# A change to a kernel

A Trainium2 kernel in raw Bass. Each change is traced through the code before it is run; then its result is given, and at the end why.

## The inputs

From the reference program:

~~~python
D_MODEL = 1024
BATCH = 1
SEQ = 256
DEPTH = 2
HEAD_DIM = 64
MOBA_HEADS = D_MODEL // (2 * HEAD_DIM)
MOBA_BLOCK = 256
MOBA_TOPK = 3
NSA_HEADS = D_MODEL // (2 * HEAD_DIM)
NSA_KV_GROUPS = 2
NSA_HEADS_PER_GROUP = NSA_HEADS // NSA_KV_GROUPS
NSA_CMP_BLOCK = 32
NSA_CMP_STRIDE = 16
NSA_CMP_HIDDEN = 256
NSA_SLC_BLOCK = 64
NSA_TOPN = 16
NSA_WINDOW = 512
NSA_FORCE_SCORE = 1e6
FOX_HEADS = D_MODEL // HEAD_DIM
D_FF = 4 * D_MODEL
REL_BUCKETS = 32
REL_MAX_DISTANCE = 1024
QUERY_BLOCK = 128
SEQ_ALIGN = MOBA_BLOCK
RMS_EPS = 1e-5
NEG_INF = -1e30
MOBA_W = MOBA_HEADS * HEAD_DIM
NSA_W = NSA_HEADS * HEAD_DIM
NSA_KV_W = NSA_KV_GROUPS * HEAD_DIM
EVEN_SPLITS = (MOBA_W, MOBA_W, MOBA_W, NSA_W) + (NSA_KV_W,) * 6 + (3 * NSA_HEADS,)
EVEN_IN = sum(EVEN_SPLITS)
FOX_W = FOX_HEADS * HEAD_DIM
ODD_SPLITS = (FOX_W, FOX_W, FOX_W, FOX_HEADS)
ODD_IN = sum(ODD_SPLITS)
N_BIAS_HEADS = MOBA_HEADS + NSA_HEADS
DEPTH_2 = 1
ATTN_HEADS = 8
ATTN_QK_DIM = 32
Q_BLOCK = 128
def setup_inputs(seed=0):
    out = dict(first_inputs(seed))
    for name, value in second_inputs(seed + 1).items():
        if name != "x":
            out[name + "_2"] = value
    return out
def setup_inputs(seed=0):
    import zlib
    import numpy as np
    out = dict(_drawn_inputs(seed))
    spreads = {}
    factors = {'mix_norm': 3.726,
     'cmp_pos_k': 7.781,
     'lambda_q1_2': 8.0,
     'lambda_k1_2': 8.0,
     'lambda_q2_2': 3.782,
     'lambda_k2_2': 34.928,
     'attn_subln_g_2': 2.985,
     'conv_b_2': 3.722,
     'ffn2_post_g_2': 3.587}
    for name, (base, spread) in spreads.items():
        noise = np.random.default_rng([zlib.crc32(name.encode()), seed]).standard_normal(out[name].shape)
        drawn = base * np.exp(spread * noise) if base else spread * noise
        out[name] = __import__('jax').numpy.asarray(drawn.astype(out[name].dtype))
    for name, factor in factors.items():
        out[name] = (out[name] * factor).astype(out[name].dtype)
    return out
~~~

## The kernel

This version passes the check below. Parts that the changes do not touch are left out, as marked.

~~~python
from contextlib import ExitStack
from itertools import groupby
import numpy as np
import concourse.bass as bass
from concourse import mybir
F32 = mybir.dt.float32
F32R = mybir.dt.float32r
BF16 = mybir.dt.bfloat16
ALU = mybir.AluOpType
ACT = mybir.ActivationFunctionType
AX = mybir.AxisListType.X
NEG = -1e30
D = 1024
KT = 8
T = 256
FF = 32
F2 = 22
# ... lines 18 to 23 stand in the diff
    chunks = []
    def cols(name, layer, ntiles, ks, per):
        pieces = []
        for runs in ntiles:
            for k in ks:
                pieces.append([(name, layer, k * 128, c, w) for c, w in runs])
        for i in range(0, len(pieces), per):
            chunks.append([p for q in pieces[i:i + per] for p in q])
    def toks(name, layer, c, w, ks, per):
        for i in range(0, len(ks), per):
            chunks.append([(name, layer, k * 128, c, w) for k in ks[i:i + per]])
    def tiles(c, n):
        return [[(c + 128 * i, 128)] for i in range(n)]
# ... lines 37 to 39 left out
    first = chunks[0]
# ... lines 41 to 46 left out
    for half in range(2):
# ... lines 48 to 62 left out
    def ffn(p):
        pieces = []
        for j in range(F2):
            for name in (p + "_w_gate_2", p + "_w_up_2"):
# ... lines 67 to 73 stand in the diff
    toks("w_in_2", 0, 4096, 16, k8, 8)
    cols("w_in_2", 0, tiles(0, 8), k8, 16)
    toks("w_in_2", 0, 1024, 512, k8, 4)
    half = [("w_out_2", 0, k * 128, n * 128, 128) for k in MIXK for n in range(4)]
# ... lines 78 to 82 left out
def pack(inputs):
    out = []
    for chunk in plan():
        parts = []
# ... lines 87 to 92 left out
        out.append(np.ascontiguousarray(np.concatenate(parts, axis=1)).reshape(-1))
# ... lines 94 to 102 left out
def constants():
# ... lines 104 to 118 left out
    put("ndist", np.concatenate([diag, -(d + 128), diag], axis=1))
    put("valid", np.stack([(i >= 31) * 1.0, np.ones(128)], axis=1))
    dist = 255 - np.arange(512)
    bucket = np.where(dist < 0, 32, sum((dist >= b).astype(int) for b in BOUNDS))
# ... lines 123 to 129 stand in the diff
_at = 0
for _n, _w in VECS:
    VEC_AT[_n] = (_at, _w)
    _at += _w
NVEC = _at
def vectors(inputs):
    def col(a):
        return np.ascontiguousarray(np.asarray(a).reshape(-1, 128).T)
    def row(a):
        return np.broadcast_to(np.asarray(a).reshape(1, -1), (128, np.asarray(a).size))
# ... lines 140 to 142 left out
    conv = np.concatenate([col(inputs["conv_w_2"][0][w])[:, :, None] for w in range(4)], axis=2).reshape(128, 48)
    parts = {
        "mix0": col(inputs["mix_norm"][0]), "mix1": col(inputs["mix_norm"][1]),
        "mlp0": col(inputs["mlp_norm"][0]), "mlp1": col(inputs["mlp_norm"][1]),
# ... lines 147 to 153 stand in the diff
        "ssmg": col(inputs["ssm_norm_g_2"]),
        "bf": row(inputs["odd_b_forget"]), "dtb": row(inputs["dt_bias_2"]), "alog": row(inputs["a_log_2"]),
        "lam": row(np.concatenate([np.asarray(inputs[f"lambda_{n}_2"]).reshape(-1) for n in ("q1", "q2", "k1", "k2")])),
        "posk": col(inputs["cmp_pos_k"][0]), "posv": col(inputs["cmp_pos_v"][0]),
        "w2k": np.concatenate([inputs["cmp_k_w2"][0][:128], inputs["cmp_k_w2"][0][128:]], axis=1),
# ... lines 159 to 165 stand in the diff
class Eng:
    def __init__(self, g, step):
        self.g, self.step, self.n, self.met = g, step, 0, {}
    def wait_ge(self, sem, value):
        if self.met.get(sem.name, 0) < value:
            self.met[sem.name] = value
            self.g.wait_ge(sem, value)
    def wait(self, token):
        if token:
            self.wait_ge(*token)
    def link(self, ins):
        ins.then_inc(self.step, 1)
        self.n += 1
    def settle(self):
        if self.n:
            self.wait_ge(self.step, self.n)
class Gemm:
    def __init__(self, name, kind, nt, nk, per, drain, kmajor=0, after=2, fixed=(), wide=False):
        self.name, self.kind, self.nt, self.nk, self.per = name, kind, nt, nk, per
        self.drain, self.kmajor, self.after, self.fixed = drain, kmajor, after, fixed
        self.blocks, self.events = [], []
        self.bank, self.free, self.end, self.out, self.lows = {}, {}, {}, {}, {}
        self.lowered = name in ("up0", "up1", "gate1", "gate2")
        order = []
        if kind == "cols":
            n0 = 0
            if per == 2 * nk:
                n0 = kmajor or 2
                order += [(n, k, n // 2, 2 * k + n if name == "r" else n % 2 * nk + k) for k in range(nk) for n in range(n0)]
            elif kmajor:
                n0 = kmajor
                order += [(n, k, (k * n0 + n) // per, (k * n0 + n) % per) for k in range(nk) for n in range(n0)]
            elif per == nk:
                order += [(n, k, n, k) for n in range(2) for k in range(nk - 1)]
                order += [(n, nk - 1, n, nk - 1) for n in range(2)]
                n0 = 2
# ... lines 202 to 205 left out
            shared = kmajor if wide else 6 if drain == "pg" else nt
# ... lines 207 to 218 left out
        return next((u for u, tiles in enumerate(self.tiles) if n in tiles), 0)
# ... lines 220 to 223 left out
def gemms():
    return [
# ... lines 226 to 252 left out
        Gemm("xt0", "small", 1, 0, 0, "ev_dve"), Gemm("xt1", "small", 1, 0, 0, "ev_dve"),
        Gemm("xt2", "small", 1, 0, 0, "ev_dve"), Gemm("xt3", "small", 1, 0, 0, "ev_dve"),
        Gemm("cb0", "small", 1, 0, 0, "ev_act"), Gemm("cb1", "small", 1, 0, 0, "ev_act"),
        Gemm("mv", "toks", 512, 8, 4, "ev_act"),
# ... lines 257 to 263 stand in the diff
    drained = {"ev_dve": 0, "ev_act": 0, "h_eo": 0, "h_oo": 0, "pg": 0}
    last = {}
    for G in products:
# ... lines 267 to 270 left out
        for p in range(len(G.tiles)):
# ... lines 272 to 274 left out
            drained[G.drain] += len(G.tiles[p]) if G.drain == "pg" else 1
# ... lines 276 to 285 left out
        for i, (n, k, c, at) in enumerate(G.order):
            left_chunk[c], left_pair[pair(n)] = i, i
        seen = set()
        G.first = chunk
        for i, (n, k, c, at) in enumerate(G.order):
            fresh = c not in seen
# ... lines 292 to 294 left out
            signals = left_chunk[c] == i or left_pair[pair(n)] == i
# ... lines 296 to 304 left out
        at = G.events.index(early[-1])
        late = G.events[at + 1:]
        G.events = [x for x in G.events[:at] if x not in early]
# ... lines 308 to 310 left out
    return [e for _, e in ends]
def stream_no(c, at=0):
# ... lines 313 to 319 stand in the diff
    chunks = plan()
    widths = [sum(p[4] for p in c) for c in chunks]
    starts = np.concatenate([[0], np.cumsum([128 * w for w in widths])]).tolist()
    ctx = ExitStack()
    with ctx:
        S = {n: ctx.enter_context(nc.semaphore("s_" + n)) for n in SEMS}
        products = gemms()
        G = {p.name: p for p in products}
# ... lines 328 to 335 left out
        def place(name, n, dt=F32, at=None):
            size = n * (2 if dt == BF16 else 4)
            if at is None:
                o = top[0]
                top[0] += (size + 31) // 32 * 32
                assert top[0] <= nc.sbuf_usable_end, (name, top[0])
            else:
                o = at[0]
                at[0] += (size + 31) // 32 * 32
                assert at[0] <= at[1], (name, at)
            return nc.alloc_sbuf_tensor_at(name, [128, n], dt, offset=o)
# ... lines 347 to 349 left out
        H = place("h", KT * T)
        x_at = top[0]
        XB = place("xb", 2 * KT * T, F32R)
        XH, XL = XB[:, 0:KT * T], XB[:, KT * T:2 * KT * T]
        ah_at = top[0]
        al_at = ah_at + 4 * FF * T
        AB = place("ab", 2 * FF * T, F32R)
        AH, AL = AB[:, 0:FF * T], AB[:, FF * T:2 * FF * T]
# ... lines 358 to 361 left out
        V = place("vecs", NVEC)
# ... lines 363 to 372 left out
        NM = place("nm", 16)
        SM = place("sm", 16)
        RS = place("rs", 16)
        EPS = place("eps", 2)
# ... lines 377 to 384 left out
        PT = [place(f"pt{i}", 384) for i in range(3)]
        TF = [place(f"tf{i}", 512, at=f_at) for i in range(4)]
        SG = [place(f"sg{i}", T, at=f_at) for i in range(2)]
        TMP = [place(f"tmp{i}", 512) for i in range(2)]
        def mid():
            return [top[0], nc.sbuf_usable_end]
        def over(hi):
            return [ah_at + 1024 * hi, ah_at + 1024 * FF], [al_at + 1024 * hi, al_at + 1024 * FF]
        ra, rl, m = *over(KT), mid()
# ... lines 394 to 409 left out
        ra, rl, m = *over(KT + 4), mid()
        o_q = place("o_q", 8 * T, at=ra)
        o_k = place("o_k", 8 * T, at=rl)
        o_v = [place("o_v0", D, at=ra), place("o_v1", D, at=rl)]
# ... lines 414 to 416 left out
        (ra, rl), m = over(12), mid()
        ra = [ra[0], ah_at + 1024 * (F2 + 2)]
        U = place("m_u", 12 * 259, at=rl)
        m_k = place("m_k", 4 * T, at=rl)
# ... lines 421 to 426 stand in the diff
        m_d = [place(f"m_d{i}", 512, at=xs_at) for i in range(2)]
        m_xdt = [place(f"m_xdt{i}", D, at=[o + 8192, o + 12288]) for i, o in enumerate((ah_at, al_at))]
        m_eb = [place(f"m_eb{i}", 384, at=[o, o + 1536]) for i, o in
                enumerate((ah_at + 1024, ah_at + 2560, al_at + 1024, al_at + 2560))]
        DT, ADT, NA = CQ[:, 0:32], CQ[:, 32:64], CQ[:, 64:96]
# ... lines 432 to 437 stand in the diff
            return C[:, o:o + w]
        def v_(name, i=0, n=None):
            o, w = VEC_AT[name]
            return V[:, o + i:o + i + (w - i if n is None else n)]
# ... lines 442 to 447 left out
        def tile(k):
            return slice(k * T, k * T + T)
# ... lines 450 to 473 left out
        def hi_to(e, c):
            while e.split < min(c + 1, len(chunks)):
# ... lines 476 to 479 left out
                if i >= HLN:
                    e.wait_ge(S["gemm"], end_of[i - HLN])
# ... lines 482 to 508 left out
        def sp_gemm(e, p):
            for kind, i in p.events:
                if kind == "chunk":
                    fetch_to(e, i + 2)
        def act_gemm(e, p, after=None, drain=None, ahead=2, first=None):
            for kind, i in p.events:
                if kind == "chunk":
                    hi_to(e, min(i + 2, p.first + p.chunks - 1 + ahead))
                    if first and i == p.first:
                        first(e)
                elif kind == "after":
                    if after:
                        after(e)
                elif drain:
                    drain(e, i)
        def dve_gemm(e, p, behind, after=None, drain=None, ahead=2, first=None, between=None, tight=0):
            for kind, i in p.events:
                if kind == "chunk":
                    lo_to(e, min(i + 2 - behind, p.first + p.chunks - 1 + ahead))
                    if first and i == p.first:
                        first(e)
                    if between and i > p.first:
                        between(e, i - p.first)
                elif kind == "after":
                    if after:
                        lo_to(e, i + 2 - tight)
                        after(e)
                elif drain:
                    drain(e, i)
        def pe_chunk(e, c, at=0):
            e.wait_ge(S["lo"], stream_no(c, at))
            return WH[c % HLN], WL[c % HLN]
        def pe_cols(e, p, ks, xb, ready, after=None, part=slice(None)):
            x2 = xb[:, :].rearrange("p (a t) -> p a t", a=2)
            xh, xl = x2[:, 0, :], x2[:, 1, :]
            special = p.kmajor or (2 if p.per in (p.nk, 2 * p.nk) else 0)
            done = 0
            def wide(n, k, c, at):
                if k == 0:
                    e.wait(p.free[p.unit(n)])
                e.wait_ge(S["hi"], stream_no(c, at))
                ready(e, ks[k])
                e.g.matmul(two(PS[p.bank[p.unit(n)]][:, :]), WH[c % HLN][:, at * 128:at * 128 + 128],
                           x2[:, :, tile(ks[k])], start=k == 0, stop=False, skip_group_check=True)
            def narrow(n, k, c, at):
                e.wait_ge(S["lo"], stream_no(c, at))
                return e.g.matmul(PS[p.bank[p.unit(n)]][:, 256:512], WL[c % HLN][:, at * 128:at * 128 + 128],
                                  xh[:, tile(ks[k])], start=False, stop=k == p.nk - 1, skip_group_check=True)
            def threefold(n, k, c, at):
                if k == 0:
                    e.wait(p.free[p.unit(n)])
                o = PS[p.bank[p.unit(n)]][:, 256 * (n % 2):256 * (n % 2) + 256]
                wh, wl = pe_chunk(e, c, at)
                ready(e, ks[k])
                sl, cs = slice(at * 128, at * 128 + 128), tile(ks[k])
                pair = n < special
                start = k == 0 and (n % 2 == 0 or not pair)
                e.g.matmul(o, wh[:, sl], xh[:, cs], start=start, stop=False, skip_group_check=pair)
                e.g.matmul(o, wh[:, sl], xl[:, cs], start=False, stop=False, skip_group_check=pair)
                return e.g.matmul(o, wl[:, sl], xh[:, cs], start=False, stop=k == p.nk - 1, skip_group_check=pair)
            for (c, split), blocks in groupby(p.blocks[part], lambda block: (block[2], p.split(block[0]))):
                blocks = list(blocks)
                if split:
                    for n, k, _, at, _, _ in blocks:
                        wide(n, k, c, at)
                for n, k, _, at, _, signals in blocks:
                    ins = (narrow if split else threefold)(n, k, c, at)
                    if signals:
                        ins.then_inc(S["gemm"], 1)
                    if k == p.nk - 1:
                        done += 1
                        if after and done == p.after:
                            after(e)
        def pe_toks(e, p, ready, part=slice(None)):
            w = p.nt
            for _, k, c, at, fresh, signals in p.blocks[part]:
                wh, wl = pe_chunk(e, c, at)
# ... lines 586 to 597 left out
        def pe_narrow(e, p, ready, after=None):
# ... lines 599 to 612 left out
        def x_ready(n):
            def ready(e, k):
                e.wait_ge(S["xl"], x_no(n, k))
            return ready
# ... lines 617 to 650 left out
        def pe_finish(n, free, toks=True):
            def f(e):
                for t in free:
                    e.wait(t)
                e.wait_ge(S["d_c"], 16)
                if n > 4:
                    e.wait_ge(S["ysum"], n - 4)
                else:
                    e.wait_ge(S["acc"], acc_no(n, KT - 1, sums_of(n) - 1))
                o = PS[MISC]
                ins = e.g.matmul(o[:, 0:T], c_("ones1024"), ACC[:, :], start=True, stop=True)
                if sums_of(n) == 2:
                    ins = e.g.matmul(o[:, T:2 * T], c_("ones1024"), ACC2[:, :], start=True, stop=True)
                else:
                    for tb in range(2 if toks else 1):
                        ins = e.g.matmul(o[:, T + tb:T + tb + 1], ACC[:, tb * 128:tb * 128 + 128],
                                         c_("ones1024")[:, 0:1], start=True, stop=True)
                ins.then_inc(S["nrm"], 1)
            return f
# ... lines 670 to 673 left out
        def rsqrt_sums(e, w, eps, no):
            e.wait_ge(S["eps"], 1)
            e.g.activation(RB[:, 0:w], PS[MISC][:, 0:w], ACT.Ln,
                           bias=EPS[:, 0:1] if eps == 1e-5 else EPS[:, 1:2]).then_inc(S["rl"], 1)
# ... lines 678 to 681 left out
        def rsqrt_dve(e, a, b, o, factor=1.0):
            e.link(e.g.tensor_tensor(b, o, o, ALU.mult))
            e.settle()
            e.link(e.g.scalar_tensor_tensor(out=b, in0=b, scalar=-0.5 * factor, in1=a, op0=ALU.mult, op1=ALU.mult))
            e.settle()
            return e.g.scalar_tensor_tensor(out=o, in0=b, scalar=1.5 * factor, in1=o, op0=ALU.add, op1=ALU.mult)
        def norm_width(n, toks):
            return T + 2 if toks else T
        def dve_finish(n, eps, toks=True, then=None):
# ... lines 691 to 701 left out
        def act_finish(n, eps, toks=True):
# ... lines 703 to 713 left out
        def dve_to(p, dst, n, by=None):
            def drain(e, u):
                tiles = p.tiles[u]
# ... lines 717 to 736 left out
        def act_toks(p, dst, lo, n):
            def drain(e, tb):
                e.wait_ge(*p.end[tb])
                e.wait_ge(S["r"], n + 1)
                e.g.activation(dst[tb][:, lo:lo + p.nt], PS[p.bank[tb]][:, 0:p.nt], ACT.Copy,
                               scale=rt(tb)).then_inc(S["ev_act"], 1)
            return drain
        class Attention:
# ... lines 745 to 749 left out
            def pv(self, i):
# ... lines 751 to 769 left out
        def act_exp_biased(e, A, i):
# ... lines 771 to 773 left out
            e.g.activation(p[:, 128:384], p[:, 128:384], ACT.Exp, scale=-1.0, bias=nm(i)[:, 1:2],
                           accum_out=sm(i)[:, 1:2]).then_inc(S["ex"], 1)
# ... lines 776 to 783 left out
        def act_turned(e, A, q):
            j = A.pv(q)
            e.wait_ge(S["tp"], j + 1)
            if j >= 3:
                e.wait_ge(S["pv"], j - 3 + 1)
            e.g.activation(PT[j % 3][:, :], PS[A.turn_bank(q)][:, 0:384], ACT.Copy).then_inc(S["pt"], 1)
# ... lines 790 to 800 left out
        def dve_turned(e, A, q):
            j = A.pv(q)
            e.wait_ge(S["tp"], j + 1)
            if j >= 3:
                e.wait_ge(S["pv"], j - 3 + 1)
# ... lines 806 to 809 left out
        def pool_weigh(e, A, q, no, gate=None):
# ... lines 811 to 815 left out
        def act_out(e, dst, src, pv, base):
            e.wait_ge(S["pv"], pv)
            e.g.activation(AH[:, tile(dst)], src, ACT.Copy).then_inc(S["oh"], 1)
        def dve_out(e, dst, src, base):
            e.wait_ge(S["oh"], base + 1)
            e.g.tensor_tensor(AL[:, tile(dst)], src, f32(AH[:, tile(dst)]), ALU.subtract).then_inc(S["ol"], 1)
# ... lines 822 to 825 left out
        def sp_begin(e):
# ... lines 827 to 829 left out
            for i, s in enumerate(halves):
                e.g.dma_start(RAW[1][:, s], w1[:, s]).then_inc(S[f"v{i}"], 16)
# ... lines 832 to 838 stand in the diff
            e.split = 2
            for k in range(KT):
                if k % 2 == 0:
                    s = quarters[k // 2]
                    e.wait_ge(S[f"q{k // 2}"], 16)
                    e.g.activation(WH[0][:, s], RAW[0][:, s], ACT.Copy).then_inc(S["hi"], 1)
# ... lines 845 to 849 left out
            for i, s in enumerate(halves):
                e.wait_ge(S[f"v{i}"], 16)
                e.g.activation(WH[1][:, s], RAW[1][:, s], ACT.Copy).then_inc(S["hi"], 1)
# ... lines 853 to 865 left out
        def pool_begin(e):
# ... lines 867 to 873 left out
                ins = e.g.tensor_scalar(slopeb[:, h * 128:h * 128 + 128], c_("ident"), 2.0 ** -(h + 1), 0.0, ALU.mult,
                                        ALU.add)
# ... lines 876 to 880 left out
            e.wait_ge(S["d_v"], 16)
            e.g.tensor_tensor(g12[:, :], v_("final"), v_("f1pre"), ALU.mult).then_inc(S["const"], 1)
# ... lines 883 to 923 left out
        def act_even(e):
# ... lines 925 to 941 left out
            row = TMP[1][0:16, 0:384]
# ... lines 943 to 1017 left out
                e.g.tensor_copy(TMP[1][0:16, 0:384], PS[3][0:16, 0:384]).then_inc(S["row"], 1)
# ... lines 1019 to 1094 left out
                    e.g.tensor_copy(e_ptc[1][:, :], PS[0][:, 256:512]).then_inc(S["ptc"], 1)
# ... lines 1096 to 1248 left out
            def ready(e, k):
                e.wait_ge(S["ol"], base + k + 1)
# ... lines 1251 to 1343 left out
            def ready(e, k):
                e.wait_ge(S["al"], a_no(l, k // 2))
# ... lines 1346 to 1462 left out
        def pe_odd(e):
# ... lines 1464 to 1476 left out
            for i in range(A.n + 4):
# ... lines 1478 to 1481 left out
                if 0 <= i - 3 < A.n:
                    if i - 3 < 2:
                        e.wait(G["odd"].free.get(A.turn_bank(i - 3)))
                    pe_turn(e, A, i - 3)
                q = i - 5
                if i % 2 and 0 <= q < A.n:
                    d = q // 2
                    b = d % 2
                    if d < 2:
                        e.wait(G["odd"].free.get(b))
                    else:
                        e.wait_ge(S["ol"], 8 + d - 2 + 1)
# ... lines 1494 to 1497 left out
                    for s, v, c in ((slice(0, 256), 0, slice(0, 256)), (slice(128, 256), 1, slice(256, 384))):
                        for x in range(2):
                            ins = e.g.matmul(PS[b][64 * x:64 * x + 64, s], o_v[v][:, 64 * (q + x):64 * (q + x) + 64],
                                             pts[x][:, c], start=v == 0, stop=v == 1)
                            if v:
                                ins.then_inc(S["pv"], 1)
                pe_begun(e, G["oo"], 8, {14: (0, 1), 16: (2, 3), 18: (4, 5)}.get(i, ()))
            pe_cols(e, G["oo"], range(8), AB, o_ready(8), part=slice(12, None))
        def pe_odd_scores(e, h):
# ... lines 1507 to 1512 left out
            if h == 2:
                e.wait(G["odd"].free.get(2))
# ... lines 1515 to 1522 left out
            for x in range(2):
                for at in (0, 256):
                    ins = e.g.matmul(ps[x][:, at:at + 128], identb[:, :], maskqb[:, :], start=False, stop=at == 256,
# ... lines 1526 to 1533 stand in the diff
            return f - 1 if f == 1 else 2
        def act_ffn(e, f):
            p, n = G[f"gate{f}"], 4 if f == 1 else 6
            def turn(j):
                e.wait_ge(S["gp"], f_no(f, j))
                e.g.activation(AH[:, tile(j)], TF[j % 4][:, 0:T], ACT.Copy).then_inc(S["fah"], 1)
            def silu(j):
# ... lines 1541 to 1543 left out
                e.g.activation(SG[j % 2][:, :], TF[j % 4][:, 0:T], ACT.Silu).then_inc(S["gs"], 1)
            def drain(e, u):
                i = p.tiles[u][-1]
                j = i // 2
                if p.split(i):
                    if j >= 4:
                        e.wait_ge(S["fal"], f_no(f, j - 4))
                    act_low(e, p, u, TF[j % 4][:, i % 2 * T:i % 2 * T + T])
                if j and p.tiles[u][0] % 2 == 0:
# ... lines 1553 to 1558 stand in the diff
            def rest(e):
                turn(F2 - 2)
                turn(F2 - 1)
            def combined(e):
                e.wait_ge(S["ra"], 1)
                rsqrt_act(e, RT[:, 0:T], RB[:, 0:T]).then_inc(S["ry"], 1)
# ... lines 1565 to 1578 stand in the diff
                e.wait_ge(S["fah"], f_no(f, j))
                e.g.tensor_tensor(AL[:, tile(j)], TF[j % 4][:, 0:T], f32(AH[:, tile(j)]), ALU.subtract).then_inc(S["fal"], 1)
            def drain(e, u):
# ... lines 1582 to 1592 left out
                else:
                    src = PS[p.bank[u]][:, :]
                    e.wait_ge(*p.end[u])
# ... lines 1596 to 1603 left out
                if f == 1 and 0 <= k < KT:
                    if k == 0:
                        e.settle()
                        e.wait_ge(S["sq"], sq_no(4, KT - 1, 1))
                    e.g.scalar_tensor_tensor(out=H[:, tile(k)], in0=H[:, tile(k)], scalar=v_("final", k, 1), in1=RB2[:, :],
                                             op0=ALU.mult, op1=ALU.mult).then_inc(S["y1"], 1)
            def rest(e):
                turn(F2 - 2)
                turn(F2 - 1)
            if f == 1:
                def after(e):
                    o = PS[MISC]
                    e.wait_ge(S["nrm"], 5)
# ... lines 1617 to 1619 left out
                    e.g.tensor_scalar(TMP[0][:, 0:T], o[:, 0:T], 1e-5, None, ALU.add).then_inc(S["ra2"], 1)
                    e.settle()
                    a, b = RT[:, 0:T], RT[:, T + 2:2 * T + 2]
                    e.g.tensor_scalar(a, SQ[:, 0:T], 0.0, None, ALU.add).then_inc(S["ra"], 1)
                    e.wait_ge(S["ry"], 5)
                    rsqrt_dve(e, a, b, RB[:, 0:T]).then_inc(S["r"], 1)
# ... lines 1626 to 1643 stand in the diff
                e.wait_ge(S["psa"], 3 * at + pair + 1)
                if pair:
                    e.settle()
                    e.link(e.g.tensor_tensor(ACC[:, :], ACC[:, :], q[:, 0:T], ALU.add))
                    e.settle()
                    e.g.tensor_tensor(ACC[:, :], ACC[:, :], q[:, T:2 * T], ALU.add).then_inc(S["psb"], 1)
                    e.wait_ge(S["psb"], 3 * at + pair + 1)
                else:
                    e.g.tensor_tensor(ACC[:, :], q[:, 0:T], q[:, T:2 * T], ALU.add).then_inc(S["psb"], 1)
# ... lines 1653 to 1665 stand in the diff
                e.wait_ge(*p.end[pair])
                ps = PS[p.bank[pair]]
                if pair < 3:
                    if pair == 2:
                        e.wait_ge(S["psb"], 3 * at + 1)
                    e.g.activation(TMP[pair % 2][:, :], ps[:, :], ACT.Square).then_inc(S["psa"], 1)
                else:
                    x = slice(0, T) if pair == 3 else slice(T, 2 * T)
                    e.g.activation(SQ[:, x], ps[:, x], ACT.Square).then_inc(S["pss"], 1)
            act_gemm(e, p, drain=squares, first=first)
            e.wait_ge(S["pmm"], at + 1)
            rsqrt_sums(e, T, 1e-6, ln_no(at=at)).then_inc(S["py"], 1)
        def act_new_tiles(e, at, n):
            for k in range(KT):
                e.wait(post_token(at, k))
                act_split(e, n, k)
            for pair in range(4):
                s = slice(pair * 512, pair * 512 + 512)
# ... lines 1684 to 1690 stand in the diff
                                         op1=ALU.mult).then_inc(S["pg"], 1)
            def add(k):
                e.wait_ge(S["pg"], KT * at + k + 1)
                e.g.tensor_tensor(H[:, tile(k)], H[:, tile(k)], Y[:, tile(k)], ALU.add).then_inc(S["pn_v"], 1)
            e.wait_ge(S["rl"], ln_no(at=at))
            e.link(e.g.tensor_scalar(a, PS[MISC][:, 0:T], 1e-6, None, ALU.add))
# ... lines 1697 to 1708 stand in the diff
            for k in range(1, KT):
                if k + 1 < KT:
                    scale(k + 1)
                add(k)
                dve_split(e, 5 + at, k - 1)
            dve_split(e, 5 + at, KT - 1)
            e.wait_ge(S["ysq"], 4 * at + 4)
            e.link(e.g.tensor_tensor(Y[:, 0:1024], Y[:, 0:1024], Y[:, 1024:2048], ALU.add))
            e.settle()
            e.link(e.g.tensor_tensor(Y[:, 0:512], Y[:, 0:512], Y[:, 512:1024], ALU.add))
            e.settle()
            e.g.tensor_tensor(ACC[:, :], Y[:, 0:256], Y[:, 256:512], ALU.add).then_inc(S["ysum"], 1)
        def pe_post(e, p, at, free):
            o = PS[MISC]
            for t in free:
                e.wait(t)
            e.wait_ge(S["psq"], at + 1)
# ... lines 1726 to 1733 stand in the diff
            o = PS[to.bank[0]]
            e.wait(to.free[0])
# ... lines 1736 to 1746 stand in the diff
        ROUNDS = 13
        MIXED = MIXK
        NORMS = [("grp", 0), ("sub", 0), ("sub", 1), ("grp", 1), ("sub", 2), ("sub", 3)]
# ... lines 1750 to 1765 left out
        def act_mixer(e):
            def silu_u(pair):
                for f in (2 * pair, 2 * pair + 1):
                    e.wait_ge(S["cvd"], f + 1)
                    e.g.activation(uv[:, f, 3:259], TF[f % 4][:, 0:T], ACT.Silu).then_inc(S["cts"], 1)
            def drain_u(e, slot):
# ... lines 1772 to 1774 left out
                if 0 <= pair < 6:
                    e.wait(G["mu"].out[pair])
                    e.wait_ge(S["zero"], 3)
                    for f in (2 * pair, 2 * pair + 1):
                        if f >= 4:
                            e.wait_ge(S["cts"], f - 4 + 1)
                        e.g.activation(TF[f % 4][:, 0:T], uv[:, f, 0:T], ACT.Identity, scale=v_("convw", 4 * f, 1),
                                       bias=v_("convb", f, 1)).then_inc(S["cva"], 1)
# ... lines 1783 to 1793 left out
            def act_decay(e, p):
                for x in range(2):
# ... lines 1796 to 1801 left out
                    e.g.activation(m[:, 256:384], PS[DB[x]][:, 256:384], ACT.Exp,
                                   bias=NA[:, 16 + h:17 + h]).then_inc(S["sx"], 1)
# ... lines 1804 to 1831 left out
            for i in range(ROUNDS):
                for j in (2 * i, 2 * i + 1):
                    if j < A.n:
# ... lines 1835 to 1839 left out
                        e.g.activation(p[:, 128:384], PS[b][:, 128:384], ACT.Exp, bias=nm(j)[:, 1:2],
                                       accum_out=sm(j)[:, 1:2]).then_inc(S["ex"], 1)
# ... lines 1842 to 1862 left out
                    e.g.activation(m_oa[:, tile(s)], PS[OB][:, 0:256], ACT.Copy).then_inc(S["oa"], 1)
# ... lines 1864 to 1911 left out
                        ins = e.g.tensor_scalar(d, c_("ident"), rs(2 * i)[:, tb:tb + 1], 1.0, ALU.mult, ALU.mult)
# ... lines 1913 to 1930 left out
                        ins = e.g.scalar_tensor_tensor(out=c, in0=uv[:, f, w:w + T], scalar=v_("convw", 4 * f + w, 1), in1=c,
                                                       op0=ALU.mult, op1=ALU.add)
# ... lines 1933 to 1993 left out
            e.link(e.g.tensor_scalar(SMALL[:, 180:181], v_("subln"), 1.0 - LAMBDA_INIT, None, ALU.mult))
# ... lines 1995 to 2118 left out
            def ready(e, k):
                e.wait_ge(S["ml"], mixed_no(k))
# ... lines 2121 to 2240 left out
        def _(g):
# ... lines 2242 to 2252 left out
        def _(g):
# ... lines 2254 to 2265 left out
        def _(g):
# ... lines 2267 to 2276 left out
        def _(g):
# ... lines 2278 to 2287 left out
        def _(g):
# ... lines 2289 to 2296 left out
def kernel(**inputs):
    import concourse.bacc as bacc
    from concourse.bass_utils import run_bass_kernel_spmd as run
    ins = {k: np.asarray(v) for k, v in inputs.items()}
# ... lines 2301 to 2303 left out
    aps = {n: nc.dram_tensor(n, a.shape, F32, kind="ExternalInput").ap() for n, a in arrays.items()}
    scratch = nc.dram_tensor("scratch", (16, 16 * 385), F32, kind="Internal").ap()
# ... lines 2306 to 2310 stand in the diff
~~~

## The check

Each version is built for the chip and then run in the instruction-level simulator with its race detector on. The run must end, and the outputs must be finite and agree with the reference within bounds. A version can fail by a data race, a semaphore race, a deadlock, NaN or inf, wrong values, a read of memory that it has not written, or a refusal by the build. The simulator fills memory that was never written with NaN and refuses most reads of bytes that still belong to an earlier tile.

## Change 1, to the kernel above

~~~diff
--- before.py
+++ after.py
@@ -18,6 +18,7 @@
 RAWN = 3
 HLN = 3
 CH = 2048
+TURNS = (13, 21, 29, 37)
 MIXK = [4, 5, 6, 7, 0, 1, 8, 9, 2, 10, 11, 3]
 BOUNDS = [1, 2, 3, 4, 5, 6, 7, 8, 9, 10, 11, 12, 13, 14, 15, 16, 21, 27, 35, 46, 59, 77, 99, 128, 166, 216]
 def plan():
@@ -67,7 +68,11 @@
                 pieces += [(name, 0, k * 128, j * 128, 128) for k in k8]
         for i in range(0, len(pieces), 16):
             chunks.append(pieces[i:i + 16])
-        cols(p + "_w_down_2", 0, tiles(0, 8), range(F2), 11)
+        if p == "ffn1":
+            cols(p + "_w_down_2", 0, tiles(0, 8), range(F2), 11)
+        else:
+            toks(p + "_w_down_2", 0, 0, 512, range(F2), 4)
+            toks(p + "_w_down_2", 0, 512, 512, range(F2), 4)
     ffn("ffn1")
     cols("w_in_2", 0, tiles(2560, 12), k8, 16)
     cols("w_in_2", 0, tiles(1536, 8), k8, 16)
@@ -123,7 +128,7 @@
     put("onehot", (np.arange(33)[:, None] == bucket[None, :]) * 1.0)
     return c
 VECS = [("mix0", 8), ("mix1", 8), ("mlp0", 8), ("mlp1", 8), ("final", 8), ("f1pre", 8), ("f1post", 8),
-        ("mixpre", 8), ("mixpost", 8), ("f2pre", 8), ("f2post", 8), ("subln", 1), ("convw", 48), ("convb", 12),
+        ("mixpre", 8), ("mixpost", 8), ("f2pre", 8), ("subln", 1), ("convw", 48), ("convb", 12),
         ("dskip", 8), ("ssmg", 8), ("bf", 16), ("dtb", 16), ("alog", 16), ("lam", 128), ("posk", 16), ("posv", 16),
         ("w2k", 128), ("w2v", 128), ("table", 16)]
 VEC_AT = {}
@@ -147,7 +152,6 @@
         "final": col(inputs["final_norm"]), "f1pre": col(inputs["ffn1_pre_g_2"]),
         "f1post": col(inputs["ffn1_post_g_2"]), "mixpre": col(inputs["mix_pre_g_2"]),
         "mixpost": col(inputs["mix_post_g_2"]), "f2pre": col(inputs["ffn2_pre_g_2"]),
-        "f2post": col(inputs["ffn2_post_g_2"]),
         "subln": np.concatenate([inputs["attn_subln_g_2"][0]] * 2)[:, None],
         "convw": conv, "convb": col(inputs["conv_b_2"]),
         "dskip": col(np.repeat(np.asarray(inputs["d_skip_2"]).reshape(-1), 64)),
@@ -159,7 +163,7 @@
         "w2v": np.concatenate([inputs["cmp_v_w2"][0][:128], inputs["cmp_v_w2"][0][128:]], axis=1),
         "table": table,
     }
-    return np.ascontiguousarray(np.concatenate([parts[n] for n, _ in VECS], axis=1))
+    return np.ascontiguousarray(np.concatenate([parts[n] for n, _ in VECS] + [row(inputs["ffn2_post_g_2"])], axis=1))
 RING = (0, 1, 2, 5, 6)
 MISC = 7
 LAMBDA_INIT = 0.8 - 0.6
@@ -257,7 +261,7 @@
         Gemm("mixer", "attention", 0, 0, 0, ""),
         Gemm("mo", "cols", 8, 12, 16, "pg", kmajor=4, fixed=(3, 4, 0, 1, 2)),
         Gemm("gate2", "cols", 2 * F2, 8, 16, "ev_dve", kmajor=4, after=6, fixed=(5, 6, 0, 1, 2, 3, 4), wide=True),
-        Gemm("ffn2", "cols", 8, F2, 11, "pg"),
+        Gemm("fo0", "toks", 512, F2, 4, "ev_act"), Gemm("fo1", "toks", 512, F2, 4, "ev_act"),
     ]
 def count(products, S, after):
     ends, chunk, done, ring, lows = [], 0, 0, 0, 0
@@ -313,7 +317,7 @@
     return 1 + at // 4 if c == 0 else 5 + at // 8 if c == 1 else 5 + c
 SEMS = ("dga dgp iw smv er ct0 ct1 gated iv ptd rl eps psa psb pss pr ysq ysum acc adt ah al blk blkh blkl bt0 bt1 const cq cts cum cva cvd cz d_c d_out d_scr d_v ea "
         "ev_act ev_dve rel low ex fah fal gemm gp gq gs gz h_down0 h_down1 h_eo h_oo hi lam_a lam_d lf lo mh ml mx na "
-        "nb_a nb_m nb_y nrm oa oh ol om pa pce pcm pcs pct pcx pg pmm pn_p pn_v psq pt ptc pv py q0 q1 q2 q3 r ra "
+        "d_row ht_a ht_p z0 z1 s0 s1 pre fl fy fr o_v o_p fo nb_a nb_m nb_y nrm oa oh ol om pa pce pcm pcs pct pcx pg pmm pn_v psq pt ptc pv py q0 q1 q2 q3 r ra "
         "ra2 row rq ry ry2 sbq sc sd smu sp_a sp_e sp_l sp_u spl sq sqr step_act step_dve step_pool sx sy "
         "table tp v0 v1 w0 w1 w2 wt x0 x1 x2 x3 xh xl y1 yd yn zero zs").split()
 def build(nc, wstream, cdram, vdram, xdram, scratch, out):
@@ -421,6 +425,7 @@
         m_cbt = place("m_cbt", 2 * 384, at=rl)
         m_zs = place("m_zs", 8 * T, at=ra)
         m_q = place("m_q", 4 * T, at=ra)
+        GR = place("g_row", D, at=mid())
         m_v = [place(f"m_v{i}", 512, at=m) for i in range(2)]
         xs_at = [x_at, x_at + 16384]
         m_oa = place("m_oa", 4 * T, at=xs_at)
@@ -432,6 +437,7 @@
         LAM = CQ[:, 128:136]
         uv = U[:, :].rearrange("p (f t) -> p f t", t=259)
         Y = nc.alloc_sbuf_tensor_at("y", [128, KT * T], F32, offset=ah_at + 1024 * (F2 + 2))
+        HT = nc.alloc_sbuf_tensor_at("ht", [128, 2 * D], F32, offset=ah_at + 1024 * (F2 + 2))
         PS = [ctx.enter_context(nc.psum_tensor(f"ps{i}", [128, 512], F32)) for i in range(8)]
         def c_(name):
             o, w = CONST_AT[name]
@@ -832,7 +838,7 @@
             fetch_to(e, 2)
             e.g.dma_start(C[:, :], cdram).then_inc(S["d_c"], 16)
         def act_begin(e):
-            e.g.dma_start(V[:, :], vdram).then_inc(S["d_v"], 16)
+            e.g.dma_start(V[:, :], vdram[:, 0:NVEC]).then_inc(S["d_v"], 16)
             for i, s in enumerate(quarters):
                 e.g.dma_start(H[:, s], xdram[:, s]).then_inc(S[f"x{i}"], 16)
             e.g.preload_act_table_set("natural_log_exp_and_others")
@@ -1526,8 +1532,12 @@
                                      skip_group_check=True)
                 ins.then_inc(S["sc"], 1)
         def sp_ffn(e, f):
+            if f == 2:
+                e.wait_ge(S["pv"], 48)
+                e.g.dma_start(GR[:, :], vdram[:, NVEC:NVEC + D]).then_inc(S["d_row"], 16)
             sp_gemm(e, G[f"gate{f}"])
-            sp_gemm(e, G[f"ffn{f}"])
+            for name in ("ffn1",) if f == 1 else ("fo0", "fo1"):
+                sp_gemm(e, G[name])
         def f_no(f, j):
             return F2 * (f - 1) + j + 1
         def p_no(f):
@@ -1553,6 +1563,10 @@
                     silu(j - 1)
                 if j > 1 and i % 2:
                     turn(j - 2)
+                if f == 2 and i in TURNS:
+                    g = TURNS.index(i)
+                    e.wait_ge(S["ht_p"], g + 1)
+                    e.g.activation(HT[:, g * 512:g * 512 + 512], PS[MISC][:, :], ACT.Copy).then_inc(S["ht_a"], 1)
                 if i == 2 * F2 - 1:
                     silu(j)
                     e.g.preload_act_table_set("natural_log_exp_and_others")
@@ -1565,14 +1579,19 @@
                 e.wait_ge(S["ra2"], 1)
                 rsqrt_act(e, TMP[0][:, 0:T], RB2[:, :]).then_inc(S["ry2"], 1)
             act_gemm(e, p, after=combined if f == 1 else act_finish(n, 1e-6, toks=False), drain=drain)
-            act_post(e, G[f"ffn{f}"], p_no(f), rest)
             if f == 1:
+                act_post(e, G["ffn1"], p_no(f), rest)
                 act_new_tiles(e, 0, 5)
+            else:
+                act_last(e, rest)
         def pool_ffn(e, f):
             for j in range(F2):
                 e.wait_ge(S["gs"], f_no(f, j))
                 e.g.tensor_tensor(TF[j % 4][:, 0:T], SG[j % 2][:, :], TF[j % 4][:, T:2 * T], ALU.mult).then_inc(S["gp"], 1)
-            pool_post(e, G[f"ffn{f}"], p_no(f))
+            if f == 1:
+                pool_post(e, G["ffn1"], p_no(f))
+            else:
+                pool_last(e)
         def dve_ffn(e, f):
             p, n = G[f"gate{f}"], 4 if f == 1 else 6
             def turn(j):
@@ -1626,18 +1645,122 @@
             else:
                 after = dve_finish(6, 1e-6, toks=False)
             dve_gemm(e, p, 1, after=after, drain=drain)
-            dve_gemm(e, G[f"ffn{f}"], 1, first=rest)
             if f == 1:
+                dve_gemm(e, G["ffn1"], 1, first=rest)
                 lo_to(e, G["mu"].first + 1)
-            dve_post(e, G[f"ffn{f}"], p_no(f), 0.5)
+                dve_post(e, G["ffn1"], p_no(f), 0.5)
+            else:
+                dve_last(e, rest)
         def pe_ffn(e, f):
             n = 4 if f == 1 else 6
             free = [(S["r"], 4)] if f == 1 else [(S["pr"], 2)]
             def ready(e, k):
                 e.wait_ge(S["fal"], f_no(f, k))
-            pe_cols(e, G[f"gate{f}"], range(8), XB, x_ready(n), after=pe_finish(n, free, toks=False))
-            pe_cols(e, G[f"ffn{f}"], range(F2), AB, ready)
-            pe_post(e, G[f"ffn{f}"], p_no(f), [(S["ra2"], 1)] if f == 1 else [(S["r"], 7)])
+            finish = pe_finish(n, free, toks=False)
+            if f == 1:
+                pe_cols(e, G["gate1"], range(8), XB, x_ready(n), after=finish)
+                pe_cols(e, G["ffn1"], range(F2), AB, ready)
+                pe_post(e, G["ffn1"], p_no(f), [(S["ra2"], 1)])
+                return
+            at = 0
+            for g, n0 in enumerate(TURNS):
+                pe_cols(e, G["gate2"], range(8), XB, x_ready(n), after=finish if g == 0 else None,
+                        part=slice(at, 8 * (n0 - 1)))
+                at = 8 * (n0 - 1)
+                pe_residual(e, g)
+            pe_cols(e, G["gate2"], range(8), XB, x_ready(n), part=slice(at, None))
+            pe_last(e, ready)
+        def pe_residual(e, g):
+            tb, half = g // 2, g % 2
+            if g:
+                e.wait_ge(S["ht_a"], g)
+            else:
+                e.wait_ge(S["r"], 7)
+            for x in range(4):
+                s = (4 * half + x) * T + tb * 128
+                ins = e.g.transpose(PS[MISC][:, x * 128:x * 128 + 128], H[:, s:s + 128], c_("ident"))
+            ins.then_inc(S["ht_p"], 1)
+        def pe_last(e, ready):
+            def thirds(p, k, c, at, tb):
+                wh, wl = pe_chunk(e, c, at)
+                ready(e, k)
+                if k == 0:
+                    e.wait(p.free[tb])
+                o, s, w = PS[p.bank[tb]][:, :], slice(k * T + tb * 128, k * T + tb * 128 + 128), slice(at * 512, at * 512 + 512)
+                e.g.matmul(o, AH[:, s], wh[:, w], start=k == 0, stop=False)
+                e.g.matmul(o, AL[:, s], wh[:, w], start=False, stop=False)
+                return e.g.matmul(o, AH[:, s], wl[:, w], start=False, stop=k == F2 - 1)
+            for half in range(2):
+                p = G[f"fo{half}"]
+                final = p.blocks[20:] if half else []
+                for _, k, c, at, fresh, signals in p.blocks[:22 - len(final)]:
+                    for tb in range(2):
+                        ins = thirds(p, k, c, at, tb)
+                    if signals:
+                        ins.then_inc(S["gemm"], 1)
+                for tb in range(2) if final else ():
+                    for _, k, c, at, fresh, signals in final:
+                        ins = thirds(p, k, c, at, tb)
+                        if k == F2 - 1:
+                            ins.then_inc(S["gemm" if tb else "fo"], 1)
+        def z(half, tb):
+            return TF[2 * half + tb][:, :]
+        def ended(half, tb):
+            return (S["fo"], 1) if half and tb == 0 else G[f"fo{half}"].end[tb]
+        def act_last(e, rest):
+            def square(half, tb):
+                e.wait_ge(*ended(half, tb))
+                e.g.activation(TMP[tb][:, :], PS[G[f"fo{half}"].bank[tb]][:, :], ACT.Square,
+                               accum_out=SM[:, 2 * half + tb:2 * half + tb + 1]).then_inc(S[f"s{half}"], 1)
+            act_gemm(e, G["fo0"], drain=lambda e, tb: square(0, tb), first=rest)
+            act_gemm(e, G["fo1"], ahead=0)
+            e.wait_ge(S["pre"], 1)
+            for tb in range(2):
+                square(1, tb)
+                e.wait_ge(S["s1"], tb + 1)
+                e.g.activation(RS[:, tb:tb + 1], SM[:, 2 + tb:3 + tb], ACT.Ln, scale=1.0 / D,
+                               bias=NM[:, tb:tb + 1]).then_inc(S["fl"], 1)
+                e.wait_ge(S["fl"], tb + 1)
+                e.g.activation(RS[:, tb:tb + 1], RS[:, tb:tb + 1], ACT.Exp, scale=-0.5).then_inc(S["fy"], 1)
+            e.wait_ge(S["o_v"], 2)
+            e.g.dma_start(out[:, D + 512:2 * D], HT[:, D + 512:2 * D]).then_inc(S["d_out"], 16)
+        def pool_last(e):
+            e.wait_ge(S["fr"], 1)
+            e.wait_ge(S["z0"], 1)
+            e.link(e.g.tensor_scalar(z(0, 0), z(0, 0), RS[:, 0:1], 1.0, ALU.mult, ALU.mult))
+            e.settle()
+            e.g.tensor_tensor(HT[:, 0:512], z(0, 0), HT[:, 0:512], ALU.add).then_inc(S["o_p"], 1)
+        def dve_last(e, rest):
+            def gained(half, tb):
+                e.wait_ge(S[f"s{half}"], tb + 1)
+                e.wait_ge(S["d_row"], 16)
+                e.g.tensor_tensor(z(half, tb), PS[G[f"fo{half}"].bank[tb]][:, :], GR[:, half * 512:half * 512 + 512],
+                                  ALU.mult).then_inc(S[f"z{half}"], 1)
+            def factor(tb):
+                a, b, o = NM[:, 4 + tb:5 + tb], NM[:, 8 + tb:9 + tb], RS[:, tb:tb + 1]
+                e.wait_ge(S["s1"], tb + 1)
+                e.link(e.g.scalar_tensor_tensor(out=a, in0=SM[:, 2 + tb:3 + tb], scalar=1.0 / D, in1=NM[:, tb:tb + 1],
+                                                op0=ALU.mult, op1=ALU.add))
+                e.wait_ge(S["fy"], tb + 1)
+                rsqrt_dve(e, a, b, o, 0.5).then_inc(S["fr"], 1)
+                e.wait_ge(S["fr"], tb + 1)
+            def summed(half, tb):
+                at = tb * D + half * 512
+                e.wait_ge(S[f"z{half}"], tb + 1)
+                e.wait_ge(S["ht_a"], 4)
+                e.g.scalar_tensor_tensor(out=HT[:, at:at + 512], in0=z(half, tb), scalar=RS[:, tb:tb + 1],
+                                         in1=HT[:, at:at + 512], op0=ALU.mult, op1=ALU.add).then_inc(S["o_v"], 1)
+            dve_gemm(e, G["fo0"], 1, first=rest, drain=lambda e, tb: gained(0, tb))
+            e.wait_ge(S["s0"], 2)
+            e.g.tensor_scalar(NM[:, 0:2], SM[:, 0:2], 1.0 / D, 1e-6, ALU.mult, ALU.add).then_inc(S["pre"], 1)
+            dve_gemm(e, G["fo1"], 0, ahead=0)
+            gained(1, 0)
+            factor(0)
+            summed(1, 0)
+            gained(1, 1)
+            factor(1)
+            summed(1, 1)
+            summed(0, 1)
         def pool_post(e, p, at):
             for pair in range(3):
                 q = TMP[pair % 2]
@@ -1653,13 +1776,7 @@
                     e.wait_ge(S["psb"], 3 * at + pair + 1)
             e.wait_ge(S["pss"], 2 * at + 1)
             e.g.tensor_tensor(ACC[:, :], ACC[:, :], SQ[:, 0:T], ALU.add).then_inc(S["psq"], 1)
-            if at == 2:
-                for k in range(1, KT, 2):
-                    e.wait_ge(S["pg"], KT * at + k + 1)
-                    e.g.tensor_tensor(H[:, tile(k)], H[:, tile(k)], Y[:, tile(k)], ALU.add).then_inc(S["pn_p"], 1)
         def post_token(at, k):
-            if at == 2:
-                return (S["pn_p"], k // 2 + 1) if k % 2 else (S["pn_v"], 2 * KT + k // 2 + 1)
             return S["pn_v"], KT * at + k + 1
         def act_post(e, p, at, first=None):
             def squares(e, pair):
@@ -1684,7 +1801,7 @@
                 e.g.activation(Y[:, s], H[:, s], ACT.Square).then_inc(S["ysq"], 1)
         def dve_post(e, p, at, factor):
             a, b = RT[:, 0:T], RT[:, T + 2:2 * T + 2]
-            gname = ("f1post", "mixpost", "f2post")[at]
+            gname = ("f1post", "mixpost")[at]
             def scale(k):
                 e.g.scalar_tensor_tensor(out=Y[:, tile(k)], in0=PS[p.bank[p.unit(k)]][:, T * (k % 2):T * (k % 2) + T],
                                          scalar=v_(gname, k, 1), in1=RB[:, 0:T], op0=ALU.mult,
@@ -1697,12 +1814,6 @@
             e.wait_ge(S["py"], at + 1)
             rsqrt_dve(e, a, b, RB[:, 0:T], factor).then_inc(S["pr"], 1)
             e.wait_ge(S["pr"], at + 1)
-            if at == 2:
-                for k in range(0, KT, 2):
-                    scale(k)
-                    scale(k + 1)
-                    add(k)
-                return
             scale(0)
             add(0)
             scale(1)
@@ -1726,8 +1837,7 @@
             e.g.matmul(o[:, 0:T], c_("ones1024"), ACC[:, :], start=True, stop=False)
             e.wait_ge(S["pss"], 2 * at + 2)
             e.g.matmul(o[:, 0:T], c_("ones1024"), SQ[:, T:2 * T], start=False, stop=True).then_inc(S["pmm"], 1)
-            if at < 2:
-                pe_idle(e, p, at)
+            pe_idle(e, p, at)
         def pe_idle(e, p, at):
             wh, _ = pe_chunk(e, p.first + p.chunks)
             to = G["mu" if at == 0 else "gate2"]
@@ -1736,11 +1846,12 @@
             for i in range(36):
                 e.g.matmul(o[:, 0:T], wh[:, 0:128], AH[:, tile(i % 8)], start=True, stop=True)
         def sp_end(e):
-            for k in range(1, KT, 2):
-                e.wait(post_token(2, k - 1))
-                e.wait(post_token(2, k))
-                s = slice((k - 1) * T, (k + 1) * T)
-                e.g.dma_start(out[:, s], H[:, s]).then_inc(S["d_out"], 16)
+            e.wait_ge(S["o_v"], 1)
+            e.g.dma_start(out[:, 512:D], HT[:, 512:D]).then_inc(S["d_out"], 16)
+            e.wait_ge(S["o_p"], 1)
+            e.g.dma_start(out[:, 0:512], HT[:, 0:512]).then_inc(S["d_out"], 16)
+            e.wait_ge(S["o_v"], 3)
+            e.g.dma_start(out[:, D:D + 512], HT[:, D:D + 512]).then_inc(S["d_out"], 16)
             e.wait_ge(S["d_out"], 64)
         MIX = Attention(40, 16, (MISC, 2), (5,), 40, every=2)
         OB, YB, NB, DB = 0, 1, 6, (3, 4)
@@ -2306,5 +2417,5 @@
     out = nc.dram_tensor("out", (128, KT * T), F32, kind="ExternalOutput").ap()
     build(nc, aps["wstream"], aps["consts"], aps["vecs"], aps["xt"], scratch, out)
     r = run(nc, [arrays], core_ids=[0])
-    y = np.asarray(r.results[0]["out"]).reshape(128, KT, T)
-    return np.ascontiguousarray(y.transpose(2, 1, 0)).reshape(1, T, D)
+    y = np.asarray(r.results[0]["out"]).reshape(128, 2, D)
+    return np.ascontiguousarray(y.transpose(1, 0, 2)).reshape(1, T, D)
~~~

### Trace

1. The hunks in order.
- `TURNS = (13, 21, 29, 37)`.
- `plan`: the ffn2 down weights become two `toks` streams of 512 columns, 4 k per chunk.
- `VECS` and `vectors`: `f2post` leaves; a D-wide row is appended after `NVEC`.
- `gemms`: `ffn2` becomes `fo0`, `fo1` (toks, drain `ev_act`).
- `SEMS`: new names; `pn_p` is dropped.
- `GR` placed at `mid()`; `HT` placed at the offset of `Y`.
- `act_begin` loads `vdram[:, 0:NVEC]`.
- `sp_ffn`: DMA into `GR` after `pv` >= 48.
- `act_ffn` drain: copy of `PS[MISC]` into `HT` at `TURNS`.
- New `pe_residual`, `pe_last`, `act_last`, `pool_last`, `dve_last` (TF, TMP, SM, NM, RS, HT).
- `at == 2` branches removed from the post functions.
- `sp_end` and the host reshape are token-major.

2. Chunks. 22 k at 4 per chunk gives 6 chunks per half, five of 2048 columns (`CH`) and one of 1024. `w = slice(at*512, ...)` with at 0..3 fits. `blocks[20:]` is k = 20, 21, the last chunk of `fo1`; `blocks[:20]` is the rest. For tb 0 the last matmul increments `fo`, for tb 1 `gemm`. Whether `count` expects one `gemm` increment for that chunk is in left-out lines; `signals` at line 295 is true only for the chunk's last block, which gives one.

3. `GR` and `m_v`. `mid()` returns a fresh list `[top[0], ...]`, and `m = mid()` for the mixer starts at the same `top[0]`. So `GR` (4096 bytes) lies over `m_v[0]` and `m_v[1]` (2048 each). Is the DMA ordered after the last read of `m_v`? The wait is `pv` >= 48. `MIX = Attention(40, 16, ..., 40, every=2)`: a base of 40 and 16 items taken two at a time suggests 8 increments, 40 + 8 = 48. The body of `pv` is left out. The reader `gained` waits `d_row` 16.

4. `HT` over `Y`. Both are 8192 bytes at `ah_at + 1024*24`; AH tiles 0..21 end at 22 KiB. The last users of `Y` are the post of at = 1: ACT squares into `Y`, DVE sums ending in `ysum`. `pe_finish(6)` waits `ysum` >= 2, then `nrm`, and `r` 7 follows. `pe_residual(0)` waits `r` >= 7, increments `ht_p`, and the ACT copy waits `ht_p`. The chain orders the first `HT` write after `Y`.

5. `PS[MISC]`. g = 0 waits `r` 7, the same token the old `pe_post` used before overwriting MISC. g = 1..3 wait `ht_a` >= g, the completion of the previous copy. Four fp32 transposes fill disjoint 128-column ranges, and nothing accumulates. g = 0: tb 0, features 0..511, into `HT[0:512]`; g = 3: tb 1, half 1, s = (4+x)*256+128, into `HT[1536:2048]` = `tb*D + half*512`. Layouts agree with the host reshape (128, 2, D). `H` was finished before the split that `x_ready(6)` waits for, and nothing writes it later.

6. Splitting gate2. Parts end at blocks 96, 160, 224, 288: multiples of 16, so on chunk edges with 8 blocks per tile. `done` restarts per call; the first part holds 12 tiles, so `after=6` fires inside it. Does the drain meet `i in TURNS`? `i = p.tiles[u][-1]` is odd for a pair or for an up tile, and 13, 21, 29, 37 are odd. Deadlock question: PE issues turn 0 after tile 11; ACT copies at the drain of tile 13; PE waits `ht_a` 1 after tile 19, which needs only tile 13 ended. `r` 7 needs `nrm`, issued after tile 5, and the finish events on DVE and ACT, which sit before later drains. No cycle appears in the printed lines.

7. Missing `ev_act` increments. `fo0` and `fo1` name `ev_act` as drain, but `square` and `gained` never increment it. `p.free[tb]` of `fo0` and `fo1` refer to earlier users of the bank. `RING` has five banks and four are taken, so `fo1` need not reuse a bank of `fo0`. Earlier users are gate2 units, drained by `ev_dve`. The bank assignment is left out.

8. PSUM readers. `square` waits `ended`; `gained` waits `s{half}` >= tb+1. So ACT and DVE read each bank in turn. PE writes the tb 1 bank while ACT reads the tb 0 bank of `fo1`: different banks. Each DVE instruction has one PSUM input; `pool_last` touches SBUF only.

9. `TF` reused as `z`. Last readers are the turns for j = 18..21: ACT `fah`, then DVE `fal`. `gained` overwrites on DVE. PE's `ready(k)` waits `fal` for every k up to 21 before `fo0` ends, then `s0`, then `gained`. The write-after-read is closed through completion tokens.

10. `TMP[tb]`. Written by `square(0, tb)` and again by `square(1, tb)` on ACT. Between them stands `wait_ge(pre, 1)`, and `pre` follows DVE's wait on `s0` >= 2. Both first writes are complete. Earlier readers in `pool_post` end before `psq`, `pmm`, `pr`, all upstream of gate2.

11. Small tiles. `SM[0:2]` come from `accum_out` under `s0`; `NM[0:2]` = SM/D + 1e-6 under `pre`. ACT: Ln(SM[2+tb]/D + NM[tb]) after `s1` and `pre`, then Exp after `fl`. DVE `factor` reads `NM[tb]`, its own earlier write: it waits `s1`, which follows ACT's wait on `pre`, so the write is complete. `a` is linked; `rsqrt_dve` writes `b`, settles (covering `a`), reads, settles, writes `o` after `fy`. Value: a = mean square + eps, o = 0.5·o(1.5 − 0.5·a·o²), the factor 0.5 as before. `summed` reads `RS` after the `fr` wait. ACT writes `RS[1]` while Pool reads `RS[0]`: different bytes. The table set is preloaded at i = 43.

12. Outputs. `o_v` 1 = `summed(1,0)`, HT[512:1024]; 2 = `summed(1,1)`, HT[1536:2048], sent by ACT; 3 = `summed(0,1)`, HT[1024:1536]. All come from DVE in order and match the DMA slices. `o_p` covers HT[0:512]. Does Pool's read of `HT[0:512]` follow the ACT copy? It waits `fr`, which follows `fy`; and PE waited `ht_a` 3 before `fo` ended, which covers copy 0. Four DMAs of 16 give `d_out` 64, and only the full 64 is waited for. The `d_out` increment from ACT's queue can only be counted toward that total.

13. Removed waits. `pn_p`, `pg`, `psa`, `pss`, `pmm` for at = 2 leave together with their producers. The old `r` 7 wait moves to `pe_residual`. `dve_gemm(fo1, 0, ahead=0)` runs `lo_to` to the final chunk before `gained(1,0)`; those splits need ACT's `hi` for the same chunk and PE progress on earlier chunks, which does not wait on later DVE work.

14. Weighing. Every new access traced in the printed lines is ordered. The riskiest is the DMA into `GR` over `m_v`, closed by `e.wait_ge(S["pv"], 48)` if the mixer's count ends at 48; next are the `free` tokens of step 7. Neither shows a fault in the printed lines. The version is expected to pass.

Verdict before the run: it passes the check (chance of passing: 66 in 100).

### Result

The version passed the check. It also gave the right result on a Trainium2 chip.

## Why change 1 passed

A near version failed with a data race:

~~~text
PsumBankConflict: PSUM bank conflict (core 0): DVE READ(ps6) and the earlier Activation READ(ps6) both use PSUM bank 6, partitions 0-31, and nothing orders them: the earlier instruction is Activation instruction #967 and engine DVE is only synchronized with Activation instructions through #965.
Prior Instruction I-3289 : ACT Activation wait:S[s_gemm]>=303 out=[dt.float32@tmp0_97_set:[[512, 128], [1, 512]], dt.float32@sm_75_set:[[16, 128], [1, 1]]] in=[dt.float32@ps6_set:[[512, 128], [1, 512]], 0, 1, 0] func=ActivationFunctionType.Square  update:S[s_s0]++1
[cut]
~~~

From that version to this one:

~~~diff
--- before.py
+++ after.py
@@ -1733,5 +1733,5 @@
         def dve_last(e, rest):
             def gained(half, tb):
-                e.wait_ge(*ended(half, tb))
+                e.wait_ge(S[f"s{half}"], tb + 1)
                 e.wait_ge(S["d_row"], 16)
                 e.g.tensor_tensor(z(half, tb), PS[G[f"fo{half}"].bank[tb]][:, :], GR[:, half * 512:half * 512 + 512],
~~~

The easiest place to break is in the output banks of `fo0` and `fo1`, each of which has two readers on different engines. `square` on ScalarE and `gained` on VectorE both read `PS[G[f"fo{half}"].bank[tb]][:, :]`.

The rule comes from the Trainium skill, page "PSUM — Partial Sum Buffer": two engines on one bank × quadrant at once collide, read against read included. The run then ends with status 1004, and the readers mostly get wrong data.

The line that keeps it right is `e.wait_ge(S[f"s{half}"], tb + 1)` in `gained`. `square` waits `ended(half, tb)` and increments `s{half}` on its own activation. The VectorE read therefore starts only after the matmuls and the Square have both completed.

The near version waited on `ended(half, tb)` in `gained`, which is the same token `square` waits on, so both readers were released together. The message names I-3289, the Square that reads `ps6`, writes `tmp0` and `sm`, and does `s_s0`++. That is `square(0, 0)`. The line of the DVE read is cut, but `gained(0, 0)` reads the same bank, `G["fo0"].bank[0]`, and the wait in `gained` is the only line that differs. DVE is synchronized with Activation only through #965, and the Square is #967. Message and skill page agree. The near version on a chip: not run.

The trace in hindsight. Step 8 decided it: `gained` waits on `s{half}`, so the two readers take each bank in turn. 

Several steps rested on left-out lines or a guess. Step 2 relied on the `gemm` count, step 3 guessed 40 + 8 = 48 for `pv`, step 6 relied on `p.tiles` and on where the finish events sit, and step 7 relied on the banks and `free` tokens. The passing run with the race detector on showed none of these failing.

Step 14 ranked the `GR` DMA as the riskiest access. The near version failed at step 8's bank instead.

To carry over. When a change gives one PSUM bank × quadrant two readers on different engines, check that the second is ordered after the first reader's completion, as here by a wait on its increment. Waiting on the matmul's end token is not enough, because reads against reads collide too.
